# A change to a kernel

A Trainium2 kernel in Tile. Each change is traced through the code before it is run; then its result is given, and at the end why.

## The inputs

From the reference program:

~~~python
D_MODEL = 1024
BATCH = 1
SEQ = 128
DEPTH = 2
DEC_BATCH = 1
DEC_SEQ = 256
PAST_LEN = 128
GRID_W = 64
N_BRANCH = 4
BRANCH_W = 256
RET_HEADS = 4
RET_DK = 64
RET_DV = 64
S5_GROUPS = 16
S5_GROUP_CH = 16
S5_STATE = 64
GLA_HEADS = 4
GLA_DK = 32
GLA_DV = 64
GLA_RANK = 16
GLA_TAU = 16.0
NA_HEADS = 4
NA_DH = 64
NA_WIN_H = 8
NA_WIN_W = 16
D_FF = 4 * D_MODEL
CHUNK = 64
QBLOCK = 128
ROPE_BASE = 10000.0
EPS = 1e-6
IN_SIZES = (RET_HEADS * RET_DK, RET_HEADS * RET_DK, RET_HEADS * RET_DV, RET_HEADS * RET_DV,
            S5_GROUPS * S5_GROUP_CH,
            GLA_HEADS * GLA_DK, GLA_HEADS * GLA_DK, GLA_HEADS * GLA_DV, GLA_HEADS * GLA_DV, 2 * GLA_RANK,
            NA_HEADS * NA_DH, NA_HEADS * NA_DH, NA_HEADS * NA_DH)
D_IN = sum(IN_SIZES)
kernel_name = 'hybrid_diffusion_gated_branch_step'
_first_inputs = setup_inputs
_narrow_inputs = setup_inputs
~~~

The reference program's inputs, by name, type and shape:

~~~text
x_prompt: float32 [1, 128, 1024]
x_sample: float32 [1, 256, 1024]
c: float32 [1, 1024]
cache_na_k: float32 [1, 2, 128, 4, 64]
cache_na_v: float32 [1, 2, 128, 4, 64]
state_ret: float32 [1, 2, 2, 4, 64, 64]
state_s5: float32 [1, 2, 2, 16, 64, 2]
state_gla: float32 [1, 2, 2, 4, 32, 64]
c_ctx: float32 [1024]
w_ada: float32 [2, 1024, 6144]
b_ada: float32 [2, 6144]
g_norm: float32 [2, 4, 1024]
w_in: float32 [2, 1024, 2848]
ret_log_decay: float32 [2, 2, 4]
ret_gn: float32 [2, 256]
s5_lambda_re: float32 [2, 2, 16, 64]
s5_lambda_im: float32 [2, 2, 16, 64]
s5_log_dt: float32 [2, 2, 16]
s5_b_re: float32 [2, 2, 16, 64, 16]
s5_b_im: float32 [2, 2, 16, 64, 16]
s5_c_re: float32 [2, 2, 16, 16, 64]
s5_c_im: float32 [2, 2, 16, 16, 64]
s5_d: float32 [2, 256]
s5_w_glu: float32 [2, 256, 512]
s5_b_glu: float32 [2, 512]
gla_w_gate: float32 [2, 2, 16, 128]
gla_b_gate: float32 [2, 2, 128]
gla_gn: float32 [2, 256]
na_rpb: float32 [2, 4, 15, 31]
w_branch: float32 [2, 4, 256, 1024]
w_merge: float32 [2, 1024, 4096]
b_merge: float32 [2, 4096]
w_out: float32 [2, 1024, 1024]
w_mlp1: float32 [2, 1024, 4096]
w_mlp2: float32 [2, 4096, 1024]
~~~

## The kernel

This version passes the check below. Parts that the changes do not touch are left out, as marked.

~~~python
import math
from contextlib import ExitStack
import numpy as np
import concourse.bacc as bacc
import concourse.bass as bass
from concourse import bass_utils, mybir
from concourse.tile import TileContext
F32 = mybir.dt.float32
F32R = mybir.dt.float32r
I32 = mybir.dt.int32
U8 = mybir.dt.uint8
AF = mybir.ActivationFunctionType
ALU = mybir.AluOpType
ADD, SUB, MUL = ALU.add, ALU.subtract, ALU.mult
D = 1024
NCTX = 128
NLAT = 256
T = NCTX + NLAT
DEPTH = 2
KT = D // 128
FF = 4096
EPS = 1e-6
G = 16
NB = T // 8
GRID_W = 64
_OFF = np.cumsum([0, 256, 256, 256, 256, 256, 128, 128, 256, 256, 32, 256, 256, 256])
O_RQ, O_RK, O_RV, O_RG, O_SU, O_GQ, O_GK, O_GV, O_GG, O_GLR, O_NQ, O_NK, O_NV = [int(o) for o in _OFF[:13]]
C_GN, C_BADA, C_BMRG, C_BGLU, C_RGN, C_GGN, C_GB, C_RLC, C_RLB = 0, 32, 80, 112, 116, 118, 120, 122, 126
NCOL = 134
class Kernel:
    def __init__(self, ctx, tc, d):
        self.tc, self.nc, self.d = tc, tc.nc, d
        ent = ctx.enter_context
        self.sb = ent(tc.tile_pool(name="sb", bufs=1))
        self.ps = ent(tc.tile_pool(name="ps", bufs=1, space=bass.MemoryType.PSUM))
        self.n = 0
        self.stream = []
        self.loaded = []
    def tile(self, tag, shape, dt=F32, bufs=1):
        self.n += 1
        return self.sb.tile(list(shape), dt, tag=tag, name=f"{tag}_{self.n}", bufs=bufs)
    def c1(self, shape=(128, T), dt=F32):
        return self.tile("c1", shape, dt, 6)
    def c3(self, shape, dt=F32):
        return self.tile("c3", shape, dt, 6)
    def mid(self, shape, dt=F32):
        return self.tile("mid", shape, dt, 3)
    def sm(self, shape, dt=F32):
        return self.tile("sm", shape, dt, 12)
    def row(self, tag, dt=F32, shape=(128, 8, T)):
        return self.tile(tag, shape, dt, 1)
    def psum(self, tag, shape, bufs):
        self.n += 1
        return self.ps.tile(list(shape), F32, tag=tag, name=f"{tag}_{self.n}", bufs=bufs)
    def mmps(self, n=T, p=128):
        return self.psum("mm", [p, n], 3)
    def xps(self, n=512, p=128):
        return self.psum("mx", [p, n], 5)
    def split(self, hi, lo, src):
        self.nc.scalar.copy(hi, src)
        self.nc.vector.tensor_tensor(lo, src, hi.bitcast(F32), op=SUB)
    def queue(self, aps):
        self.stream += list(aps)
    def prefetch(self, n):
        nc = self.nc
        while self.stream and len(self.loaded) < n:
            ap = self.stream.pop(0)
            cols = ap.shape[-1]
            wf = self.tile("wf", [128, 1024], bufs=3)
            nc.sync.dma_start(wf[:, :cols], ap)
            wh = self.tile("wh", [128, 1024], F32R, 3)
            wl = self.tile("wl", [128, 1024], F32R, 3)
            self.split(wh[:, :cols], wl[:, :cols], wf[:, :cols])
            self.loaded.append((wh, wl))
    def next_w(self):
        self.prefetch(3)
        return self.loaded.pop(0)
    def mm3(self, out, lh, ll, rh, rl, start, stop):
        mm = self.nc.tensor.matmul
        mm(out, lh, rh, start=start, stop=False)
        mm(out, lh, rl, start=False, stop=False)
        mm(out, ll, rh, start=False, stop=stop)
    def gemm_a(self, out, xs, start=True, stop=True, m=128):
        wh, wl = self.next_w()
        for k, (xh, xl) in enumerate(xs):
            self.mm3(out, wh[:, k * m:(k + 1) * m], wl[:, k * m:(k + 1) * m], xh, xl,
                     start and k == 0, stop and k == len(xs) - 1)
    def load(self, tag, name, shape, dt=F32, eng=None):
        t = self.tile(tag, shape, dt)
        (eng or self.nc.gpsimd).dma_start(t, self.d[name])
        return t
    def constants(self):
# ... lines 93 to 100 left out
        self.gmask = self.tile("gmask", [128, 7, 128], U8)
        nc.scalar.copy(self.gmask, gm)
        self.rope = self.load("rope", "c_rope", [128, 2, NLAT])
        self.ones = self.tile("ones", [128, 128])
        nc.vector.memset(self.ones, 1.0)
        self.sel = self.load("sel", "c_sel", [2, 2, 128], eng=nc.scalar)
        self.negh = self.tile("negh", [128, 12])
        nc.vector.memset(self.negh, -0.5)
        self.glrp = self.tile("glrp", [128, T])
        nc.gpsimd.memset(self.glrp, 0.0)
        self.wgate = self.tile("wgate", [128, 2, 128])
        nc.gpsimd.memset(self.wgate, 0.0)
    def exp_acc(self, out, x, n):
        v = self.nc.vector
        kf, r, p, ki = self.sm([128, n]), self.sm([128, n]), self.sm([128, n]), self.sm([128, n], I32)
        v.tensor_scalar(kf, x, 1.0 / math.log(2.0), 12582912.0, op0=MUL, op1=ADD)
        v.tensor_scalar(kf, kf, 12582912.0, -126.0, op0=SUB, op1=ALU.max)
        v.tensor_scalar(kf, kf, 127.0, None, op0=ALU.min)
        v.scalar_tensor_tensor(r, kf, -0.693359375, x, op0=MUL, op1=ADD)
# ... lines 120 to 127 left out
    def cmul(self, eng, ore, oim, are, aim, bre, bim, shape, neg_im=False):
        m = [self.c1(shape) for _ in range(4)]
        eng.tensor_tensor(m[0], are, bre, op=MUL)
        eng.tensor_tensor(m[1], aim, bim, op=MUL)
        eng.tensor_tensor(m[2], are, bim, op=MUL)
        eng.tensor_tensor(m[3], aim, bre, op=MUL)
        eng.tensor_tensor(ore, m[0], m[1], op=SUB)
        eng.tensor_tensor(oim, m[2], m[3], op=ADD)
        if neg_im:
            eng.tensor_scalar(oim, oim, -1.0, None, op0=MUL)
    def s5_setup(self):
# ... lines 139 to 145 left out
        dt, xr, xi, e = (self.tile(f"s5t{i}", sh) for i in range(4))
# ... lines 147 to 151 left out
        v.tensor_scalar(q, xi, 1.0 / (2 * math.pi), 12582912.0, op0=MUL, op1=ADD)
        v.tensor_scalar(q, q, 12582912.0, None, op0=SUB)
        c1, c2 = 6.28125, 1.93500518798828125e-3
        v.scalar_tensor_tensor(r, q, -c1, xi, op0=MUL, op1=ADD)
# ... lines 156 to 169 left out
        for _ in range(2):
# ... lines 171 to 190 left out
        coef = self.tile("s5coef", [128, 2, n])
# ... lines 192 to 196 left out
        v.tensor_tensor(d2, nr, lim, op=MUL)
        v.tensor_tensor(a1, a1, d2, op=SUB)
        v.tensor_tensor(coef[:, 1], a1, den, op=MUL)
        mu = self.tile("s5mu", [128, 2, 2, n])
# ... lines 201 to 204 left out
        pw = self.tile("s5pw", [128, 2, n, 9])
        pv = self.tile("s5pv", [128, 2, n, 8])
# ... lines 207 to 215 left out
    def s5_tables(self, l, ev, ew):
# ... lines 217 to 233 left out
        for a in range(4):
            vt = self.mid([128, 2, 2, 2, 128])
            for dr in range(2):
                dp = slice(dr * 8 + 2 * a, dr * 8 + 2 * a + 2)
                ldp = slice(l * 16 + dr * 8 + 2 * a, l * 16 + dr * 8 + 2 * a + 2)
                sh = [128, 2, 8, 16]
                vv = self.c3([128, 2, 2, 8, 16])
                self.cmul(ev, vv[:, 0], vv[:, 1],
                          bb[:, 0, dp].unsqueeze(2).to_broadcast(sh), bb[:, 1, dp].unsqueeze(2).to_broadcast(sh),
                          self.s5_pv[:, 0, ldp].unsqueeze(3).to_broadcast(sh),
                          self.s5_pv[:, 1, ldp].unsqueeze(3).to_broadcast(sh), sh)
                ps = self.xps()
                for ri in range(2):
                    for j in range(2):
                        s = 2 * ri + j
                        nc.tensor.transpose(ps[:, s * 128:(s + 1) * 128],
                                            vv[:, ri, j].rearrange("p k h -> p (k h)"), self.ident)
                nc.scalar.copy(vt[:, :, dr], ps.rearrange("p (r j n) -> p r j n", r=2, j=2))
            nc.sync.dma_start(d["s5_vt"][l, a], vt)
        for a in range(4):
            half = a // 2
            w = self.mid([128, 2, 2, 2, 9, 16])
            for dr in range(2):
                dp = slice(dr * 8 + 2 * a, dr * 8 + 2 * a + 2)
                ldp = slice(l * 16 + dr * 8 + 2 * a, l * 16 + dr * 8 + 2 * a + 2)
                sh = [128, 2, 9, 16]
                self.cmul(ew, w[:, 0, dr], w[:, 1, dr],
                          bc[:, 1, 0, dp].unsqueeze(2).to_broadcast(sh), bc[:, 1, 1, dp].unsqueeze(2).to_broadcast(sh),
                          self.s5_pw[:, 0, ldp].unsqueeze(3).to_broadcast(sh),
                          self.s5_pw[:, 1, ldp].unsqueeze(3).to_broadcast(sh), sh, neg_im=True)
            nc.sync.dma_start(d["s5_w"][l, a], w)
            if a % 2 == 0:
                ps = self.xps()
            for j in range(2):
# ... lines 268 to 272 left out
                def wt(ri, dr, lo, hi):
                    return w[:, ri, dr, j, lo:hi].rearrange("p a h -> p (a h)")
                def mm(c, lh, rh, start, stop):
                    nc.tensor.matmul(o[:, c], lh, rh, start=start, stop=stop, tile_position=(0, 32 * pp))
                f, b, z = slice(112, 240), slice(0, 112), slice(112, 128)
                mm(f, lf[0], wt(0, 0, 0, 8), True, False)
                mm(f, lf[1], wt(1, 0, 0, 8), False, False)
                mm(b, lb[0], wt(0, 1, 1, 8), False, False)
                mm(b, lb[1], wt(1, 1, 1, 8), False, False)
                mm(z, lb[0], wt(0, 1, 8, 9), False, False)
                mm(z, lb[1], wt(1, 1, 8, 9), False, True)
            if a % 2 == 1:
                nc.scalar.copy(strip[:, half], ps[:, 0:240])
                nc.vector.tensor_tensor(strip[:, half, 112:128], strip[:, half, 112:128], dg[:, half], op=ADD)
        nc.sync.dma_start(d["s5_strip"][l].rearrange("(a p) n -> p a n", p=128), strip)
    def silu_c(self, outs):
        nc = self.nc
        c, th, s = self.mid([2, D]), self.mid([2, D]), self.mid([2, D])
        nc.scalar.dma_start(c, self.d["c2"])
        nc.scalar.activation(th, c, AF.Tanh, scale=0.5)
        nc.vector.scalar_tensor_tensor(s, th, 1.0, c, op0=ADD, op1=MUL)
        self.cb = outs
        for g in range(2):
            for h in range(2):
                ps = self.xps()
                nc.tensor.matmul(ps, self.sel[:, g], s[:, h * 512:(h + 1) * 512], start=True, stop=True)
                nc.scalar.mul(outs[g][:, h * 512:(h + 1) * 512], ps, 0.5)
    def layer_cols(self, l):
        cols = self.tile("cols", [128, NCOL], bufs=2)
        self.nc.scalar.dma_start(cols, self.d["cols"][l])
        mod = self.tile("mod", [128, 48, 2], bufs=2)
        return cols, mod
    def ada(self, l, cm, first, count):
        nc = self.nc
        cols, mod = cm
        for n in range(first, first + count):
            w = self.tile("wf", [128, D], bufs=3)
            nc.sync.dma_start(w, self.d["w_ada"][l, n])
            for g in range(2):
                o = mod[:, n, g:g + 1]
                j = self.mid([128, D])
                if (2 * n + g) % 3 < 2:
                    nc.vector.scalar_tensor_tensor(j, w, 1.0, self.cb[g], op0=MUL, op1=MUL, accum_out=o)
                else:
                    nc.gpsimd.tensor_tensor(j, w, self.cb[g], op=MUL)
                    nc.scalar.activation(j, j, AF.Copy, accum_out=o)
        fs = slice(first, first + count)
        b = cols[:, C_BADA + first:C_BADA + first + count].unsqueeze(2).to_broadcast([128, count, 2])
        nc.vector.tensor_tensor(mod[:, fs], mod[:, fs], b, op=ADD)
    def mod_scale(self, tag, part, gn, plus1, half):
        v = self.nc.vector
        o = self.tile(tag, [128, 8, 2], bufs=2)
        gb = self.cols[:, C_GN + 8 * gn:C_GN + 8 * gn + 8].unsqueeze(2).to_broadcast([128, 8, 2])
        v.scalar_tensor_tensor(o, self.mod[:, 8 * part:8 * part + 8], 1.0 if plus1 else 0.0, gb, op0=ADD, op1=MUL)
        if half:
            v.tensor_scalar(o, o, 0.5, None, op0=MUL)
        return o
    def sumsq(self, acc, src, scale=1.0):
        sq = self.tile("nacc", [128, T], bufs=2) if acc is None else self.c1()
        self.nc.scalar.activation(sq, src, AF.Square, scale=scale)
        if acc is None:
            return sq
        self.nc.vector.tensor_tensor(acc, acc, sq, op=ADD)
        return acc
    def rstd_rows(self, acc):
        nc = self.nc
        ps = self.xps()
# ... lines 340 to 351 left out
    def apply_norm(self, acc, scale, shift):
# ... lines 353 to 356 left out
        for k in range(KT):
# ... lines 358 to 361 left out
            self.split(hh[:, k], hl[:, k], h)
            hs.append((hh[:, k], hl[:, k]))
        return hs
    def residual(self, m, acc):
        nc = self.nc
        rb = self.rstd_rows(acc)
        acc = None
        for k in range(KT):
            u = self.c1()
            e = (nc.vector, nc.gpsimd) if k % 2 == 0 else (nc.gpsimd, nc.vector)
            e[0].tensor_tensor(u, m[:, k], rb, op=MUL)
            e[1].tensor_tensor(self.x[:, k], self.x[:, k], u, op=ADD)
            acc = self.sumsq(acc, self.x[:, k])
        return acc
    def gate_silu(self, o, hs):
        nc = self.nc
        for i in range(2):
            ps = self.mmps()
            self.gemm_a(ps, hs)
            th = self.c1()
            nc.scalar.activation(th, ps, AF.Tanh, scale=0.5)
            nc.vector.scalar_tensor_tensor(o[:, i], th, 1.0, ps, op0=ADD, op1=MUL)
    def gemm_v(self, o, hs):
        nc = self.nc
        ps = [self.mmps(256) for _ in range(3)]
# ... lines 387 to 397 left out
    def put_branch(self, br, i, y):
        if self.brh is None:
            self.brh, self.brl = self.row("rE", F32R), self.row("rX", F32R)
        self.split(self.brh[:, 2 * br + i], self.brl[:, 2 * br + i], y)
# ... lines 402 to 425 left out
            nc.vector.scalar_tensor_tensor(xc[:, i], xc[:, i], gn[:, i:i + 1], gate[:, i], op0=MUL, op1=MUL)
        for i in range(2):
            self.put_branch(br, i, xc[:, i])
    def s5_in(self, l, hs):
        nc, d = self.nc, self.d
        for half in range(2):
            ps = self.mmps()
            self.gemm_a(ps, hs)
            su = self.c1([128, 8, NB])
            nc.scalar.copy(su.rearrange("p k c -> p c k"), ps.rearrange("p (c k) -> p c k", k=8))
            nc.scalar.dma_start(d["s5_u"][l, half * 128:(half + 1) * 128], su.rearrange("p k c -> p (k c)"))
        self.u8 = self.c3([128, G, NB])
        src = d["s5_u"][l].rearrange("(g h) (k c) -> k h g c", h=16, k=8)
        for k in range(8):
            nc.gpsimd.dma_start(self.u8[16 * k:16 * k + 16], src[k])
    def s5_scan(self, l):
        nc, d, g = self.nc, self.d, self.nc.gpsimd
        vx = self.row("rC", shape=(128, 2, 2, 16, NB))
        vs, xs = vx[:, 0], vx[:, 1]
        for a in range(4):
            vt = self.mid([128, 2, 2, 2, 128])
            nc.sync.dma_start(vt, d["s5_vt"][l, a])
            ps = self.xps()
            pv = ps[:, 0:8 * NB].rearrange("p (j d r c) -> p j d r c", j=2, d=2, r=2)
            for j in range(2):
                for dr in range(2):
                    for ri in range(2):
                        for par in range(2):
                            r = slice(64 * par, 64 * par + 64)
                            nc.tensor.matmul(pv[r, j, dr, ri], vt[:, ri, dr, j, r], self.u8[:, 4 * a + 2 * j + par],
                                             start=True, stop=True)
            for ri in range(2):
                f0, b0 = slice(2 * a, 2 * a + 2), slice(8 + 2 * a, 10 + 2 * a)
                nc.scalar.copy(vs[:, ri, f0], pv[:, :, 0, ri])
                nc.scalar.copy(vs[:, ri, b0, 0:16], pv[:, :, 1, ri, 15::-1])
                nc.scalar.copy(vs[:, ri, b0, 16:48], pv[:, :, 1, ri, 47:15:-1])
        xbd = self.row("rB", shape=(128, 2, 2, 16, NB))
        g.memset(xbd, 0.0)
        fin = self.sm([128, 2, 16])
        ls = slice(l * 16, l * 16 + 16)
        mu = self.s5_mu
        for ri in range(2):
            g.memset(xs[:, ri, :, 0:1], 0.0)
            g.tensor_copy(xs[:, ri, :, 16], self.s5_x0[:, ri, ls])
        for s in range(31):
            ns = 2 if s < 16 else 1
            c0 = slice(s, s + 17, 16) if ns == 2 else slice(16 + s, 17 + s)
            c1 = slice(s + 1, s + 18, 16) if ns == 2 else slice(17 + s, 18 + s)
            sh = [128, 2, 16, ns]
            p, q = self.sm(sh), self.sm(sh)
            xi = xs[:, :, :, c0]
            g.tensor_tensor(p, xi, mu[:, 0, :, ls].unsqueeze(3).to_broadcast(sh), op=MUL)
            for ri in range(2):
                g.tensor_tensor(q[:, ri], xi[:, 1 - ri], mu[:, 1, ri, ls].unsqueeze(2).to_broadcast([128, 16, ns]), op=MUL)
            g.tensor_tensor(p, p, vs[:, :, :, c0], op=ADD)
            if s == 15:
                g.tensor_tensor(fin, p[:, :, :, 0], q[:, :, :, 0], op=ADD)
                g.tensor_tensor(xs[:, :, :, 32], p[:, :, :, 1], q[:, :, :, 1], op=ADD)
            else:
                g.tensor_tensor(xs[:, :, :, c1], p, q, op=ADD)
        nc.gpsimd.dma_start(d["o_s5"][l], fin)
        for par in range(2):
            r = slice(64 * par, 64 * par + 64)
            for ri in range(2):
                nc.scalar.copy(xbd[r, par, ri, 0:8], xs[r, ri, 0:8])
                nc.scalar.copy(xbd[r, par, ri, 8:16, 0:16], xs[r, ri, 8:16, 15::-1])
                nc.scalar.copy(xbd[r, par, ri, 8:16, 16:48], xs[r, ri, 8:16, 47:15:-1])
        self.xbd = xbd
    def s5_out(self, l):
        nc, d = self.nc, self.d
        v = nc.vector
        y = self.c3([128, G, NB])
        ksrc = d["s5_strip"][l].rearrange("(g h) n -> h g n", h=16)
        for pp in range(2):
            mk = self.mid([128, 8, 128])
            for k in range(8):
                nc.sync.dma_start(mk[16 * k:16 * k + 16], ksrc[:, 8 * pp:8 * pp + 8, (7 - k) * 16:(7 - k) * 16 + 128])
            ps = self.xps()
            for aa in range(2):
                w = self.mid([128, 2, 2, 2, 9, 16])
                nc.sync.dma_start(w, d["s5_w"][l, 2 * pp + aa])
                for j in range(2):
                    pair = 4 * pp + 2 * aa + j
                    c = 2 * (2 * aa + j) * NB
                    for par in range(2):
                        nc.tensor.matmul(ps[:, c + par * NB:c + (par + 1) * NB], mk[:, 4 * aa + 2 * j + par],
                                         self.u8[:, 2 * pair + par], start=par == 0, stop=False)
                    for dr in range(2):
                        tt = slice(1, 9) if dr == 0 else slice(0, 8)
                        for ri in range(2):
                            nc.tensor.matmul(ps[:, c:c + 2 * NB], w[:, ri, dr, j, tt].rearrange("p a h -> p (a h)"),
                                             self.xbd[:, :, ri, dr * 8 + pair, :], start=False, stop=dr == 1 and ri == 1)
            nc.scalar.copy(y[:, 8 * pp:8 * pp + 8], ps[:, 0:8 * NB].rearrange("p (g c) -> p g c", c=NB))
        dst = d["s5_y"][l].rearrange("(g h) (k c) -> k h g c", h=16, k=8)
        for k in range(8):
            nc.gpsimd.dma_start(dst[k], y[16 * k:16 * k + 16])
        yt = self.c3([128, 2, T])
        nc.gpsimd.dma_start(yt, d["s5_y"][l].rearrange("(a p) n -> p a n", p=128))
        u = self.c3([128, 2, T])
        v.tensor_tensor(u, yt, yt, op=MUL)
        v.tensor_scalar(u, u, 0.044715, 1.0, op0=MUL, op1=ADD)
        v.tensor_tensor(u, u, yt, op=MUL)
        nc.scalar.activation(u, u, AF.Tanh, scale=math.sqrt(2.0 / math.pi))
        v.scalar_tensor_tensor(u, u, 1.0, yt, op0=ADD, op1=MUL)
        ge = self.c3([128, 2, T])
        for a in range(2):
            nc.scalar.mul(ge[:, a].rearrange("p (c k) -> p k c", k=8), u[:, a].rearrange("p (k c) -> p k c", k=8), 0.5)
        wg = self.mid([128, 2, 512])
        nc.sync.dma_start(wg, d["w_glu"][l])
        for i in range(2):
            pa, pg = self.xps(), self.xps()
            for k in range(2):
                nc.tensor.matmul(pa[:, 0:T], wg[:, k, i * 128:(i + 1) * 128], ge[:, k], start=k == 0, stop=k == 1)
                nc.tensor.matmul(pg[:, 0:T], wg[:, k, 256 + i * 128:256 + (i + 1) * 128], ge[:, k], start=k == 0, stop=k == 1)
            th, a, yb = self.c1(), self.c1(), self.c1()
            nc.scalar.activation(th, pg[:, 0:T], AF.Tanh, scale=0.5, bias=self.bglu_h[:, 2 + i:3 + i])
            nc.scalar.activation(a, pa[:, 0:T], AF.Identity, scale=0.5, bias=self.bglu_h[:, i:i + 1])
            v.scalar_tensor_tensor(yb, th, 1.0, a, op0=ADD, op1=MUL)
            self.put_branch(1, i, yb)
    def gla_in(self, l, hs):
# ... lines 546 to 556 left out
        ps = self.mmps()
        self.gemm_a(ps, hs)
        nc.scalar.mul(self.gq, ps, 32 ** -0.5)
        ps = self.mmps()
        self.gemm_a(ps, hs)
        nc.scalar.copy(self.gk, ps)
        ps = self.mmps(T, 32)
        self.gemm_a(ps, hs, m=32)
# ... lines 565 to 580 left out
        for dr in range(2):
            nc.vector.tensor_tensor(la[:, dr, :, 1:129], la[:, dr, :, 1:129],
                                    az[:, dr].rearrange("p (a b) -> p a b", b=128), op=SUB)
        nc.vector.tensor_tensor_scan(cum, rs, la.rearrange("p a b c -> p (a b c)"), 0.0, MUL, ADD)
    def gla_mix(self, l):
        nc = self.nc
        V, P = nc.vector, nc.gpsimd
# ... lines 588 to 593 left out
        cols = [slice(0, 128), slice(0, 128), slice(128, 256)]
        def grams(kx, dst):
            for i in range(3):
                ps = self.xps()
                nc.tensor.matmul(ps, kx[:, i * 128:(i + 1) * 128], qbd[:, :, i * 128:(i + 1) * 128], start=True, stop=True)
                dst(i, ps.rearrange("p (h n) -> p h n", n=128))
        for h in range(4):
            r = slice(32 * h, 32 * h + 32)
            nc.scalar.copy(qbd[r, h], q[r])
        grams(k, lambda i, ps: nc.scalar.mul(st[:, i, :, cols[i]], ps, 2.0))
        for lv in range(7):
            s = 1 << lv
            nb = 64 // s
            sh = [128, 3, nb, s]
            ex = self.c3([128, 2, T])
            e5 = ex.rearrange("p a (i b f s) -> p a i b f s", i=3, f=2, s=s)
            fi = cum[:, 0, :, 1:129].rearrange("p i (b f s) -> p i b f s", f=2, s=s)
            eb = cum[:, 1, :, 0:128].rearrange("p i (b f s) -> p i b f s", f=2, s=s)
            fm = fi[:, :, :, 0, s - 1:s].to_broadcast(sh)
            em = eb[:, :, :, 1, 0:1].to_broadcast(sh)
            P.tensor_tensor(e5[:, 0, :, :, 0], fm, fi[:, :, :, 0], op=SUB)
            P.tensor_tensor(e5[:, 0, :, :, 1], eb[:, :, :, 1], em, op=SUB)
            P.tensor_tensor(e5[:, 1, :, :, 1], fi[:, :, :, 1], fm, op=SUB)
            P.tensor_tensor(e5[:, 1, :, :, 0], em, eb[:, :, :, 0], op=SUB)
            nc.scalar.activation(ex, ex, AF.Exp, scale=1.0 / 16.0)
            kx = self.c1()
            V.tensor_tensor(kx, k, ex[:, 0], op=MUL)
            for h in range(4):
                r = slice(32 * h, 32 * h + 32)
                V.tensor_tensor(qbd[r, h], q[r], ex[r, 1], op=MUL)
            mk = self.gmask[:, lv].unsqueeze(1).to_broadcast([128, 4, 128])
            grams(kx, lambda i, ps: V.copy_predicated(st[:, i, :, cols[i]], mk, ps))
        sh = [128, 3, 128]
        fi, eb = cum[:, 0, :, 1:129], cum[:, 1, :, 0:128]
        fe = cum[:, 0, :, 128:129].to_broadcast(sh)
        ee = cum[:, 1, :, 128:129].to_broadcast(sh)
        kf, qf = self.c3([128, 2, T]), self.c3([128, 2, T])
        P.tensor_tensor(kf[:, 0].rearrange("p (i s) -> p i s", i=3), fe, fi, op=SUB)
        P.tensor_copy(kf[:, 1].rearrange("p (i s) -> p i s", i=3), eb)
        P.tensor_copy(qf[:, 0].rearrange("p (i s) -> p i s", i=3), fi)
        P.tensor_tensor(qf[:, 1].rearrange("p (i s) -> p i s", i=3), ee, eb, op=SUB)
        nc.scalar.activation(kf, kf, AF.Exp, scale=1.0 / 16.0)
        nc.scalar.activation(qf, qf, AF.Exp, scale=1.0 / 16.0)
        V.tensor_tensor(kf, kf, k.unsqueeze(1).to_broadcast([128, 2, T]), op=MUL)
        V.tensor_tensor(qf, qf, q.unsqueeze(1).to_broadcast([128, 2, T]), op=MUL)
# ... lines 639 to 676 left out
    def ret_table(self, l):
        nc = self.nc
        v = nc.vector
        delta = self.c3([128, 2, 384])
        nc.gpsimd.dma_start(delta, self.d["c_delta"])
        self.rdt = self.row("rA", shape=(128, 4, 384))
        for h in range(4):
            b = [self.cols[:, C_RLB + 4 * dr + h:C_RLB + 4 * dr + h + 1] for dr in range(2)]
            u = self.c1()
            v.tensor_scalar(u, delta[:, 0], b[0], None, op0=MUL)
            v.scalar_tensor_tensor(u, delta[:, 1], b[1], u, op0=MUL, op1=ADD)
            nc.scalar.activation(self.rdt[:, h], u, AF.Exp)
            v.tensor_tensor(self.rdt[:, h, 128:256], self.rdt[:, h, 128:256], self.ident, op=ADD)
    def ret_in(self, hs):
        nc = self.nc
        ft = self.row("rD", shape=(128, 3072))
        f = [ft[:, i * 768:(i + 1) * 768] for i in range(4)]
        self.rq, self.rk = (a.rearrange("p (a n) -> p a n", a=2) for a in f[0:2])
        self.rv = f[2].rearrange("p (a n) -> p a n", a=3)
        self.rg = f[3].rearrange("p (a n) -> p a n", a=2)
        for dst, sc in ((self.rq, 1.0), (self.rk, 0.125)):
            for pr in range(2):
                ps = self.mmps()
                self.gemm_a(ps, hs)
                raw = dst[:, pr]
                nc.scalar.mul(raw, ps, sc)
                pp = self.xps()
                nc.tensor.matmul(pp[:, 0:NLAT], self.perm, raw[:, NCTX:T], start=True, stop=True)
                m, c = self.c1([128, NLAT]), self.c1([128, NLAT])
                nc.vector.tensor_tensor(m, pp[:, 0:NLAT], self.rope[:, 1], op=MUL)
                nc.gpsimd.tensor_tensor(c, raw[:, NCTX:T], self.rope[:, 0], op=MUL)
                nc.vector.tensor_tensor(raw[:, NCTX:T], c, m, op=ADD)
        self.gemm_v(self.rv, hs)
        self.gate_silu(self.rg, hs)
    def ret_mix(self, l):
        nc = self.nc
        V = nc.vector
        v, q, k = self.rv, self.rq, self.rk
        s0 = self.mid([128, 2, 2, 128])
        nc.gpsimd.dma_start(s0, self.d["st_ret"][l])
        updn = self.c3([128, 2, 257])
        nc.gpsimd.dma_start(updn, self.d["c_updn"])
        sc = self.c3([128, 4, 128])
        for par in range(2):
            r = slice(64 * par, 64 * par + 64)
            ps = self.xps(256)
            for pr in range(2):
                nc.tensor.matmul(ps[:, pr * 128:(pr + 1) * 128], k[r, pr, 0:NCTX], q[r, pr, 0:NCTX], start=True, stop=True)
            V.tensor_tensor(sc[:, par::2], ps.rearrange("p (h n) -> p h n", n=128), self.rdt[:, par::2, 128:256], op=MUL)
        sout = self.c1([128, 2, 2, 64])
        o = self.c3([128, 2, T])
        for pr in range(2):
            lg = [self.cols[:, C_RLC + 2 * dr + pr:C_RLC + 2 * dr + pr + 1] for dr in range(2)]
            tb = self.c3([128, 768])
            qt = tb[:, 0:512].rearrange("p (d n) -> p d n", d=2)
            kt = tb[:, 512:768].rearrange("p (d n) -> p d n", d=2)
            nc.scalar.activation(qt[:, 0], updn[:, 0, 1:257], AF.Exp, scale=lg[0])
            nc.scalar.activation(qt[:, 1], updn[:, 1, 0:256], AF.Exp, scale=lg[1])
            nc.scalar.activation(kt[:, 0], updn[:, 1, 129:257], AF.Exp, scale=lg[0])
            nc.scalar.activation(kt[:, 1], updn[:, 0, 0:128], AF.Exp, scale=lg[1])
            nc.gpsimd.tensor_tensor(qt, qt, q[:, pr, NCTX:T].unsqueeze(1).to_broadcast([128, 2, NLAT]), op=MUL)
            nc.gpsimd.tensor_tensor(kt, kt, k[:, pr, 0:NCTX].unsqueeze(1).to_broadcast([128, 2, NCTX]), op=MUL)
            for dr in range(2):
                ps = self.xps(128)
                nc.tensor.transpose(ps, kt[:, dr], self.ident)
                kx = self.c1([128, 128])
                nc.scalar.copy(kx, ps)
                ps = self.xps(128)
                nc.tensor.matmul(ps, kx, v[:, 0, pr * 128:(pr + 1) * 128], start=True, stop=True)
                for par in range(2):
                    r = slice(64 * par, 64 * par + 64)
                    nc.scalar.copy(sout[r, pr, dr], ps[r, 64 * par:64 * par + 64])
            po = self.xps()
            for dr in range(2):
                nc.tensor.matmul(po[:, 128:384], s0[:, pr, dr], qt[:, dr], start=dr == 0, stop=False)
            for par in range(2):
                h = 2 * pr + par
                r = slice(64 * par, 64 * par + 64)
                ps = self.xps()
                for n, i in enumerate((2, 1)):
                    nc.tensor.matmul(ps[:, n * 256:(n + 1) * 256], k[r, pr, i * 128:(i + 1) * 128], q[r, pr, NCTX:T],
                                     start=True, stop=True)
                sl = self.c3([128, 2, NLAT])
                for n in range(2):
                    V.tensor_tensor(sl[:, n], ps[:, n * 256:(n + 1) * 256], self.rdt[:, h, n * 128:n * 128 + 256], op=MUL)
                hv = v[:, :, h * 64:(h + 1) * 64]
                nc.tensor.matmul(po[r, 0:128], hv[:, 0], sc[:, h], start=False, stop=False)
                nc.tensor.matmul(po[r, 128:384], hv[:, 2], sl[:, 0], start=False, stop=False)
                nc.tensor.matmul(po[r, 128:384], hv[:, 1], sl[:, 1], start=False, stop=True)
            nc.scalar.copy(o[:, pr], po[:, 0:T])
        nc.gpsimd.dma_start(self.d["o_ret"][l], sout)
        self.head_norm(o, self.rg, self.rgn_h, 0)
    def na_in(self, l, hs):
        nc = self.nc
        self.nk = self.tile("fa", [128, 2, 512])
        fb = self.tile("fb", [128, 1536])
# ... lines 773 to 786 left out
    def softmax(self, s):
        nc = self.nc
        mx, sm, rs = self.sm([128, 1]), self.sm([128, 1]), self.sm([128, 1])
        nc.vector.tensor_reduce(mx, s, axis=mybir.AxisListType.X, op=ALU.max, negate=True)
        nc.scalar.activation(s, s, AF.Exp, bias=mx, accum_out=sm)
        nc.vector.reciprocal(rs, sm)
        nc.vector.tensor_scalar(s, s, rs, None, op0=MUL)
    def na_mix(self, l):
        nc = self.nc
        V = nc.vector
        q, k, v = self.nq, self.nk, self.nv
        cv = self.sm_cv = self.tile("cv", [128, 256])
        nc.gpsimd.dma_start(cv, self.d["na_v"][l])
        for pr in range(2):
            bias = self.mid([128, 2, 2, 256])
            nc.gpsimd.dma_start(bias, self.d["na_bias"][l, pr])
            po = self.xps()
            for par in range(2):
                h = 2 * pr + par
                r = slice(64 * par, 64 * par + 64)
                pT = self.c3([128, 768])
                ps = self.xps()
                nc.tensor.matmul(ps[:, 0:128], q[r, pr, 0:128], k[r, pr, 0:128], start=True, stop=True)
                s = self.c1([128, 128])
                nc.scalar.copy(s, ps[:, 0:128])
                self.softmax(s)
                pt = self.xps()
                nc.tensor.transpose(pt[:, 0:128], s, self.ident)
                pc = self.c1([128, 128])
                nc.scalar.copy(pc, pt[:, 0:128])
                nc.tensor.matmul(po[r, 0:128], v[:, 0, h * 64:(h + 1) * 64], pc, start=True, stop=True)
                p3 = pT.rearrange("p (a n) -> p a n", a=3)
                for i in range(2):
                    ps = self.xps()
                    nc.tensor.matmul(ps[:, 0:384], q[r, pr, 128 * (i + 1):128 * (i + 2)], k[r, pr, 128:512], start=True, stop=True)
                    s = self.c1()
                    V.tensor_tensor(s[:, 0:256], ps[:, 0:256], bias[:, par, i], op=ADD)
                    nc.scalar.copy(s[:, 256:384], ps[:, 256:384])
                    self.softmax(s)
                    pt = self.xps()
                    for j in range(3):
                        nc.tensor.transpose(pt[:, j * 128:(j + 1) * 128], s[:, j * 128:(j + 1) * 128], self.ident)
                    nc.scalar.copy(p3[:, :, i * 128:(i + 1) * 128], pt[:, 0:384].rearrange("p (a b) -> p a b", b=128))
                for j in range(3):
                    lv = v[:, 1 + j, h * 64:(h + 1) * 64] if j < 2 else cv[:, h * 64:(h + 1) * 64]
                    nc.tensor.matmul(po[r, 128:384], lv, p3[:, j], start=j == 0, stop=j == 2)
            y = self.c1()
            nc.scalar.copy(y, po[:, 0:T])
            self.put_branch(3, pr, y)
    def gates(self, tag, j, hs):
        nc = self.nc
        gt = self.row(tag)
        for e in range(2):
            for n in range(4):
                ps = self.mmps()
                self.gemm_a(ps, hs)
                c = n * 8 + 2 * j + e
                nc.scalar.activation(gt[:, e * 4 + n], ps, AF.Tanh, scale=0.5, bias=self.bmrg_h[:, c:c + 1])
        return gt
    def up(self, dt, gt, mgh, mgl):
        nc = self.nc
        wh, wl = self.next_w()
        us = []
        for n in range(4):
            ps = self.mmps()
            for k in range(2):
                ws = slice((2 * n + k) * 128, (2 * n + k + 1) * 128)
                self.mm3(ps, wh[:, ws], wl[:, ws], self.brh[:, 2 * n + k], self.brl[:, 2 * n + k], k == 0, k == 1)
            u = self.c1()
            nc.vector.scalar_tensor_tensor(u, gt[:, (dt % 2) * 4 + n], 1.0, ps, op0=ADD, op1=MUL)
            us.append(u)
        nc.gpsimd.tensor_tensor(us[0], us[0], us[1], op=ADD)
        nc.gpsimd.tensor_tensor(us[2], us[2], us[3], op=ADD)
        nc.vector.tensor_tensor(us[0], us[0], us[2], op=ADD)
        self.split(mgh[:, dt], mgl[:, dt], us[0])
    def scaled_out(self, m, k, src, gain, scale, acc):
        nc = self.nc
        acc = self.sumsq(acc, src, scale)
        for g, cs in ((0, slice(0, NCTX)), (1, slice(NCTX, T))):
            nc.scalar.activation(m[:, k, cs], src[:, cs], AF.Copy, scale=gain[:, k, g:g + 1])
        return acc
    def layer(self, l, hook):
# ... lines 869 to 873 left out
        self.ggn_h = self._half("ggh", C_GGN, 2)
        a1 = self.mod_scale("ma1", 1, 0, True, False)
        hs = self.apply_norm(self.acc, a1, self.mod[:, 0:8])
        hook("norm1")
        self.s5_in(l, hs)
        self.gla_in(l, hs)
        self.gemm_v(self.gv, hs)
        self.gate_silu(self.gg, hs)
        self.s5_scan(l)
        self.brh, self.brl = None, None
        self.na_in(l, hs)
        self.gla_mix(l)
        self.s5_out(l)
        self.na_mix(l)
        self.ret_in(hs)
        self.ret_table(l)
        self.ret_mix(l)
        hook("mix")
        gt0 = self.gates("rC", 0, hs)
        gt1 = self.gates("rD", 1, hs)
        mgh, mgl = self.row("rA", F32R), self.row("rB", F32R)
        self.up(0, gt0, mgh, mgl)
        self.up(1, gt0, mgh, mgl)
        gt2 = self.gates("rC", 2, hs)
        self.up(2, gt1, mgh, mgl)
        self.up(3, gt1, mgh, mgl)
        gt3 = self.gates("rD", 3, hs)
        self.up(4, gt2, mgh, mgl)
        self.up(5, gt2, mgh, mgl)
        self.up(6, gt3, mgh, mgl)
        self.up(7, gt3, mgh, mgl)
        self.x = self.row("rX")
        for k in range(KT):
            nc.sync.dma_start(self.x[:, k], d["x"][k] if l == 0 else d["x_mid"][k])
        g1 = self.mod_scale("mg1", 2, 1, False, True)
        m = self.row("rE")
        acc = None
        mg = [(mgh[:, k], mgl[:, k]) for k in range(KT)]
        for k in range(KT):
            ps = self.mmps()
            self.gemm_a(ps, mg)
            acc = self.scaled_out(m, k, ps, g1, 0.5, acc)
        acc = self.residual(m, acc)
        a2 = self.mod_scale("ma2", 4, 2, True, False)
        hs = self.apply_norm(acc, a2, self.mod[:, 24:32])
        hook("norm3")
        g2 = self.mod_scale("mg2", 5, 3, False, False)
        f = self.row("rE")
        acc = None
        for half in range(2):
            hid = [self.row(t, F32R) for t in ("rA", "rB", "rC", "rD")]
            hh = [(hid[i // 8][:, i % 8], hid[2 + i // 8][:, i % 8]) for i in range(16)]
            for i in range(16):
                ps = self.mmps()
                self.gemm_a(ps, hs)
                rl, sq = self.c1(), self.c1()
                nc.scalar.activation(rl, ps, AF.Relu)
                nc.scalar.activation(sq, rl, AF.Square)
                self.split(hh[i][0], hh[i][1], sq)
                hook("mlp")
            for k in range(KT):
                ps = self.mmps()
                self.gemm_a(ps, hh[0:8], stop=False)
                self.gemm_a(ps, hh[8:16], start=False)
                if half == 0:
                    nc.scalar.copy(f[:, k], ps)
                else:
                    nc.vector.tensor_tensor(f[:, k], f[:, k], ps, op=ADD)
                    acc = self.sumsq(acc, f[:, k])
                    for g, cs in ((0, slice(0, NCTX)), (1, slice(NCTX, T))):
                        nc.scalar.activation(f[:, k, cs], f[:, k, cs], AF.Copy, scale=g2[:, k, g:g + 1])
                hook("mlp")
        self.acc = self.residual(f, acc)
        for k in range(KT):
            nc.sync.dma_start((d["x_mid"] if l < DEPTH - 1 else d["o_x"])[k], self.x[:, k])
    def _half(self, tag, c, n):
        o = self.tile(tag, [128, n], bufs=2)
        self.nc.vector.tensor_scalar(o, self.cols[:, c:c + n], 0.5, None, op0=MUL)
        return o
    def weights(self, l):
        d = self.d
        out = list(d["w_in"][l, i] for i in range(22))
        out.insert(4, d["w_glr"][l])
        mrg = [d["w_merge"][l, i] for i in range(32)]
        br = [d["w_branch"][l, i] for i in range(8)]
        out += mrg[0:16] + br[0:2] + mrg[16:24] + br[2:4] + mrg[24:32] + br[4:8]
        out += [d["w_out"][l, i] for i in range(8)]
        for half in range(2):
            out += [d["w_mlp1"][l, half * 16 + i] for i in range(16)]
            out += [d["w_mlp2"][l, half, k, s] for k in range(8) for s in range(2)]
        return out
    def run(self):
        nc, d = self.nc, self.d
        self.wq = [None] * DEPTH
        self.constants()
        cb = self.row("rD", shape=(128, 2, D))
        self.silu_c([cb[:, 0], cb[:, 1]])
        cm = [self.layer_cols(l) for l in range(DEPTH)]
        self.x = self.row("rX")
        for k in range(KT):
            nc.scalar.dma_start(self.x[:, k], d["x"][k])
        self.ada(0, cm[0], 0, 16)
        acc = None
        for k in range(KT):
            acc = self.sumsq(acc, self.x[:, k])
        self.acc = acc
        self.s5_setup()
        for l in range(DEPTH):
            self.stream += self.weights(l)
        for l in range(DEPTH):
            self.cols, self.mod = cm[l]
            todo = []
            def hook(where):
                if l == 0 and where == "norm1":
                    self.s5_tables(0, nc.vector, nc.gpsimd)
                    self.ada(0, cm[0], 16, 32)
                if l == 0 and where == "norm3":
                    todo.extend(range(48))
                    self.silu_c([self.tile("fa", [128, D]), self.tile("fb", [128, 1536])[:, 0:D]])
                if l == 0 and where == "mlp" and todo:
                    n = todo.pop(0)
                    self.ada(1, cm[1], n, 1)
                    if n == 16:
                        self.s5_tables(1, nc.gpsimd, nc.gpsimd)
            self.layer(l, hook)
def body(tc, d):
    with ExitStack() as ctx:
        dram = ctx.enter_context(tc.tile_pool(name="dram", bufs=1, space=bass.MemoryType.DRAM))
        for k, s in SCRATCH.items():
            d[k] = dram.tile(list(s), F32, tag=k, name=k)
        Kernel(ctx, tc, d).run()
def _blocks(w):
    k, n = w.shape
    return np.ascontiguousarray(w.reshape(k // 128, 128, n // 128, 128).transpose(2, 1, 0, 3)).reshape(n // 128, 128, k)
def _consts():
    f = np.float32
    c = {}
    eye = np.eye(128, dtype=f)
# ... lines 1012 to 1016 left out
    fr = np.arange(128)
    part = np.where(fr % 32 < 16, fr + 16, fr - 16)
    perm[part, fr] = 1.0
    c["c_perm"] = perm
    t = np.arange(NLAT)
    inv = (10000.0 ** (-np.arange(16, dtype=f) / 16)).astype(f)
    pos = np.where((fr % 64 < 32)[:, None], (t // GRID_W)[None], (t % GRID_W)[None]).astype(f)
    ang = pos * inv[fr % 16][:, None]
    sgn = np.where(fr % 32 < 16, -1.0, 1.0).astype(f)
    c["c_rope"] = np.ascontiguousarray(np.stack([np.cos(ang), np.sin(ang) * sgn[:, None]], 1).astype(f))
    x = np.arange(384)[None] - 128 - np.arange(128)[:, None]
# ... lines 1028 to 1040 left out
def _bias_index():
    t = np.arange(NLAT)
    r, c = t // GRID_W, t % GRID_W
    cs = np.clip(c - 8, 0, GRID_W - 16)
    ok = (c[None] >= cs[:, None]) & (c[None] < cs[:, None] + 16)
    ri = r[None] - r[:, None] + 7
    ci = np.clip(c[None] - c[:, None] + 15, 0, 30)
    return np.where(ok, ri * 31 + ci, 15 * 31)
def layout(i):
    f = np.float32
# ... lines 1051 to 1055 left out
    L = DEPTH
    def colz(v):
        return v.reshape(-1, 128).T
# ... lines 1059 to 1072 left out
    def tok(w):
        return w.reshape(2, 4, 128, 256).transpose(0, 2, 1, 3).reshape(2, 128, 1024)
    def wi(l, o, n):
        return i["w_in"][l][:, o:o + n]
    win = []
    for l in range(L):
        fm = lambda o, n: list(_blocks(np.ascontiguousarray(wi(l, o, n))))
        tm = lambda o: list(tok(np.ascontiguousarray(wi(l, o, 256))))
        win.append(np.stack(fm(O_SU, 256) + fm(O_GQ, 128) + fm(O_GK, 128) + tm(O_GV) + fm(O_GG, 256)
                            + fm(O_NQ, 256) + fm(O_NK, 256) + tm(O_NV)
                            + fm(O_RQ, 256) + fm(O_RK, 256) + tm(O_RV) + fm(O_RG, 256)))
    a["w_in"] = np.stack(win)
    a["w_glr"] = np.stack([np.ascontiguousarray(
# ... lines 1086 to 1098 left out
    def st(v):
        return v.reshape(L, 2, 8, 2, 64).transpose(3, 4, 0, 1, 2).reshape(128, L * 16)
# ... lines 1101 to 1131 left out
OUTS = {
# ... lines 1133 to 1135 left out
SCRATCH = {
    "x_mid": (KT, 128, T), "s5_u": (DEPTH, 256, T), "s5_y": (DEPTH, 256, T), "s5_strip": (DEPTH, 256, 240),
    "s5_vt": (DEPTH, 4, 128, 2, 2, 2, 128), "s5_w": (DEPTH, 4, 128, 2, 2, 2, 9, 16),
}
def unlayout(r):
    y = r["o_x"].reshape(D, T).T
    nk = r["o_nk"].transpose(0, 3, 2, 1).reshape(DEPTH, NCTX, 4, 64)
    nv = r["o_nv"].reshape(DEPTH, NCTX, 4, 64)
    ret = r["o_ret"].reshape(DEPTH, 2, 64, 2, 2, 64).transpose(0, 4, 3, 1, 2, 5).reshape(DEPTH, 2, 4, 64, 64)
    s5 = r["o_s5"].reshape(DEPTH, 2, 64, 2, 2, 8).transpose(0, 4, 5, 1, 2, 3).reshape(DEPTH, 2, 16, 64, 2)
    gl = r["o_gla"].reshape(DEPTH, 2, 4, 32, 4, 64)
    gl = np.stack([gl[:, :, h, :, h] for h in range(4)], 2)
    c = np.ascontiguousarray
    return (c(y[None, :NCTX]), c(y[None, NCTX:]), c(nk[None]), c(nv[None]), c(ret[None]), c(s5[None]), c(gl[None]))
def kernel(**inputs):
    a = layout(inputs)
    nc = bacc.Bacc("TRN2", target_bir_lowering=False, num_devices=1)
    d = {}
    for k, v in a.items():
        d[k] = nc.dram_tensor(k, list(v.shape), mybir.dt.from_np(v.dtype), kind="ExternalInput").ap()
    for k, s in OUTS.items():
        d[k] = nc.dram_tensor(k, list(s), F32, kind="ExternalOutput").ap()
# ... lines 1158 to 1164 left out
~~~

## The check

Each version is built for the chip and then run in the instruction-level simulator with its race detector on. The run must end, and the outputs must be finite and agree with the reference within bounds. A version can fail by a data race, a semaphore race, a deadlock, NaN or inf, wrong values, a read of memory that it has not written, or a refusal by the build. The simulator fills memory that was never written with NaN and refuses most reads of bytes that still belong to an earlier tile. Tile gives a tile its slot at its first write; tiles of one tag take their slots in the order in which the code first writes them, while other ready work may be reordered; a deadlock over slots is found when the kernel is built.

## Change 1, to the kernel above

~~~diff
--- before.py
+++ after.py
@@ -36,6 +36,7 @@
         self.n = 0
         self.stream = []
         self.loaded = []
+        self.background = []
     def tile(self, tag, shape, dt=F32, bufs=1):
         self.n += 1
         return self.sb.tile(list(shape), dt, tag=tag, name=f"{tag}_{self.n}", bufs=bufs)
@@ -74,7 +75,17 @@
             self.loaded.append((wh, wl))
     def next_w(self):
         self.prefetch(3)
+        self.step()
         return self.loaded.pop(0)
+    def step(self):
+        while self.background:
+            try:
+                return next(self.background[0])
+            except StopIteration:
+                self.background.pop(0)
+    def drain(self, job):
+        while job in self.background:
+            self.step()
     def mm3(self, out, lh, ll, rh, rl, start, stop):
         mm = self.nc.tensor.matmul
         mm(out, lh, rh, start=start, stop=False)
@@ -250,6 +261,7 @@
                                             vv[:, ri, j].rearrange("p k h -> p (k h)"), self.ident)
                 nc.scalar.copy(vt[:, :, dr], ps.rearrange("p (r j n) -> p r j n", r=2, j=2))
             nc.sync.dma_start(d["s5_vt"][l, a], vt)
+            yield
         for a in range(4):
             half = a // 2
             w = self.mid([128, 2, 2, 2, 9, 16])
@@ -284,6 +296,7 @@
             if a % 2 == 1:
                 nc.scalar.copy(strip[:, half], ps[:, 0:240])
                 nc.vector.tensor_tensor(strip[:, half, 112:128], strip[:, half, 112:128], dg[:, half], op=ADD)
+            yield
         nc.sync.dma_start(d["s5_strip"][l].rearrange("(a p) n -> p a n", p=128), strip)
     def silu_c(self, outs):
         nc = self.nc
@@ -316,6 +329,7 @@
                 else:
                     nc.gpsimd.tensor_tensor(j, w, self.cb[g], op=MUL)
                     nc.scalar.activation(j, j, AF.Copy, accum_out=o)
+            yield
         fs = slice(first, first + count)
         b = cols[:, C_BADA + first:C_BADA + first + count].unsqueeze(2).to_broadcast([128, count, 2])
         nc.vector.tensor_tensor(mod[:, fs], mod[:, fs], b, op=ADD)
@@ -437,7 +451,7 @@
         self.u8 = self.c3([128, G, NB])
         src = d["s5_u"][l].rearrange("(g h) (k c) -> k h g c", h=16, k=8)
         for k in range(8):
-            nc.gpsimd.dma_start(self.u8[16 * k:16 * k + 16], src[k])
+            nc.sync.dma_start(self.u8[16 * k:16 * k + 16], src[k])
     def s5_scan(self, l):
         nc, d, g = self.nc, self.d, self.nc.gpsimd
         vx = self.row("rC", shape=(128, 2, 2, 16, NB))
@@ -518,9 +532,9 @@
             nc.scalar.copy(y[:, 8 * pp:8 * pp + 8], ps[:, 0:8 * NB].rearrange("p (g c) -> p g c", c=NB))
         dst = d["s5_y"][l].rearrange("(g h) (k c) -> k h g c", h=16, k=8)
         for k in range(8):
-            nc.gpsimd.dma_start(dst[k], y[16 * k:16 * k + 16])
+            nc.sync.dma_start(dst[k], y[16 * k:16 * k + 16])
         yt = self.c3([128, 2, T])
-        nc.gpsimd.dma_start(yt, d["s5_y"][l].rearrange("(a p) n -> p a n", p=128))
+        nc.sync.dma_start(yt, d["s5_y"][l].rearrange("(a p) n -> p a n", p=128))
         u = self.c3([128, 2, T])
         v.tensor_tensor(u, yt, yt, op=MUL)
         v.tensor_scalar(u, u, 0.044715, 1.0, op0=MUL, op1=ADD)
@@ -611,10 +625,10 @@
             eb = cum[:, 1, :, 0:128].rearrange("p i (b f s) -> p i b f s", f=2, s=s)
             fm = fi[:, :, :, 0, s - 1:s].to_broadcast(sh)
             em = eb[:, :, :, 1, 0:1].to_broadcast(sh)
-            P.tensor_tensor(e5[:, 0, :, :, 0], fm, fi[:, :, :, 0], op=SUB)
-            P.tensor_tensor(e5[:, 0, :, :, 1], eb[:, :, :, 1], em, op=SUB)
-            P.tensor_tensor(e5[:, 1, :, :, 1], fi[:, :, :, 1], fm, op=SUB)
-            P.tensor_tensor(e5[:, 1, :, :, 0], em, eb[:, :, :, 0], op=SUB)
+            V.tensor_tensor(e5[:, 0, :, :, 0], fm, fi[:, :, :, 0], op=SUB)
+            V.tensor_tensor(e5[:, 0, :, :, 1], eb[:, :, :, 1], em, op=SUB)
+            V.tensor_tensor(e5[:, 1, :, :, 1], fi[:, :, :, 1], fm, op=SUB)
+            V.tensor_tensor(e5[:, 1, :, :, 0], em, eb[:, :, :, 0], op=SUB)
             nc.scalar.activation(ex, ex, AF.Exp, scale=1.0 / 16.0)
             kx = self.c1()
             V.tensor_tensor(kx, k, ex[:, 0], op=MUL)
@@ -902,6 +916,7 @@
         self.up(5, gt2, mgh, mgl)
         self.up(6, gt3, mgh, mgl)
         self.up(7, gt3, mgh, mgl)
+        hook("out")
         self.x = self.row("rX")
         for k in range(KT):
             nc.sync.dma_start(self.x[:, k], d["x"][k] if l == 0 else d["x_mid"][k])
@@ -930,7 +945,6 @@
                 nc.scalar.activation(rl, ps, AF.Relu)
                 nc.scalar.activation(sq, rl, AF.Square)
                 self.split(hh[i][0], hh[i][1], sq)
-                hook("mlp")
             for k in range(KT):
                 ps = self.mmps()
                 self.gemm_a(ps, hh[0:8], stop=False)
@@ -942,7 +956,7 @@
                     acc = self.sumsq(acc, f[:, k])
                     for g, cs in ((0, slice(0, NCTX)), (1, slice(NCTX, T))):
                         nc.scalar.activation(f[:, k, cs], f[:, k, cs], AF.Copy, scale=g2[:, k, g:g + 1])
-                hook("mlp")
+        hook("end")
         self.acc = self.residual(f, acc)
         for k in range(KT):
             nc.sync.dma_start((d["x_mid"] if l < DEPTH - 1 else d["o_x"])[k], self.x[:, k])
@@ -972,7 +986,8 @@
         self.x = self.row("rX")
         for k in range(KT):
             nc.scalar.dma_start(self.x[:, k], d["x"][k])
-        self.ada(0, cm[0], 0, 16)
+        for _ in self.ada(0, cm[0], 0, 16):
+            pass
         acc = None
         for k in range(KT):
             acc = self.sumsq(acc, self.x[:, k])
@@ -982,19 +997,21 @@
             self.stream += self.weights(l)
         for l in range(DEPTH):
             self.cols, self.mod = cm[l]
-            todo = []
             def hook(where):
                 if l == 0 and where == "norm1":
-                    self.s5_tables(0, nc.vector, nc.gpsimd)
-                    self.ada(0, cm[0], 16, 32)
+                    for _ in self.s5_tables(0, nc.vector, nc.gpsimd):
+                        pass
+                    self.background.append(self.ada(0, cm[0], 16, 32))
+                if l == 0 and where == "out":
+                    while self.background:
+                        self.step()
                 if l == 0 and where == "norm3":
-                    todo.extend(range(48))
                     self.silu_c([self.tile("fa", [128, D]), self.tile("fb", [128, 1536])[:, 0:D]])
-                if l == 0 and where == "mlp" and todo:
-                    n = todo.pop(0)
-                    self.ada(1, cm[1], n, 1)
-                    if n == 16:
-                        self.s5_tables(1, nc.gpsimd, nc.gpsimd)
+                    self.background.append(self.ada(1, cm[1], 0, 48))
+                    self.background.append(self.s5_tables(1, nc.gpsimd, nc.gpsimd))
+                if l == 0 and where == "end":
+                    while self.background:
+                        self.step()
             self.layer(l, hook)
 def body(tc, d):
     with ExitStack() as ctx:
~~~

### Trace

**1. The hunks in order.**
- `__init__`: adds the Python list `self.background`.
- `next_w`: one `self.step()` between `prefetch(3)` and the pop. `step` advances the first generator, and `drain` has no caller.
- `s5_tables`: yields after each `s5_vt` store and after each pass of the second `a` loop. On the printed lines, tags `mid`, `c1`, `c3`, `mx`.
- `ada`: yields after each `n`. Tags `wf` (3), `mid` (3); reads `self.cb`.
- `s5_in`, `s5_out`: ten-odd SBUF/DRAM transfers move from gpsimd to sync.
- `gla_mix`: four subtractions into `ex` move from gpsimd to vector.
- `layer`: adds hooks "out" and "end", removes both "mlp" hooks.
- `run`: first `ada` is exhausted by a loop. `ada(0, cm[0], 16, 32)` becomes background from norm1, and `ada(1, ..., 0, 48)` plus `s5_tables(1)` from norm3. "out" and "end" empty the list.

**2. Do the generators run at all?** A function containing `yield` does nothing until advanced. The call in `run` is looped over with `for _ in`, and so is `s5_tables(0)`. The others sit in `background`, advanced by `next(self.background[0])`. On StopIteration the job is popped and the `while` moves on, so the tail of `ada` (the bias addition) executes. No call is lost.

**3. Is `mod` complete before use?** In layer 0, `a1` and `self.mod[:, 0:8]` need columns 0 to 15, made by the looped call in `run`. Columns 16 to 47 are first read by `mod_scale("mg1", 2, ...)`, after `hook("out")` has emptied the list. Layer 1 columns are finished by "end". This closes on those two hooks.

**4. The queue moves.** The `u8` load, the `dst[k]` store and the `yt` load have the same addresses and dtype as before, and are plain F32 copies. The Trainium skill's DMA page gives SP simple loads and stores. It also warns that the same queue does not order a read after a write. The DRAM buffers are tiles of the `dram` pool (`dram.tile(...)` in `body`), so the dependency of `yt` on the eight stores is tracked per tile and waited on by semaphore. Nothing is found there.

**5. The vector subtractions.** `fm`, `em`, `fi`, `eb` and `e5` are F32 views starting at partition 0, two SBUF inputs in one quadrant, and the output is in SBUF. `cum` is already written by `tensor_tensor_scan` on vector, with the dependency kept by Tile. These operands are legal.

**6. The second background pair.** Layer 0's MLP makes 2·(16 + 16) = 64 `next_w` calls. `ada(1)` takes 48 yields and `s5_tables(1)` 8, so both end within the 64 calls. The `ps` opened at `a % 2 == 0` is held over one yield, but the printed MLP code takes only `mm`, not `mx`. Its `self.cb` lies in `fa` and `fb`, whose next printed writer is layer 1's `na_in`, after "end". The lines that allocate `bb`, `bc`, `strip` and `dg` are left out, and no guess is made about them.

**7. Which buffer does the first background `ada` read?** `run` has `cb = self.row("rD", shape=(128, 2, D))`, and `silu_c` stores those views with `self.cb = outs`. `row` gives one slot: `self.tile(tag, shape, dt, 1)`. Previously all 32 passes ran inside `hook("norm1")`. Question: does anything take `rD` before the 32 passes are over now?

`ret_in` has `ft = self.row("rD", shape=(128, 3072))`. Weights consumed before it, from `weights` and `win`: su 2, gq 1, gk 1, glr 1, gv 2, gg 2, nq 2, nk 2, nv 2 = 15. One `next_w` per weight makes one step, so passes 1 to 15 (n = 16 to 30) are written by then. Call 16 is the first gemm of `ret_in`. It issues pass 16, and then `nc.scalar.mul(raw, ps, sc)` is the first write of `ft`. Passes 17 to 32 (n = 32 to 47) are coded after that, and each still reads `self.cb[g]`, the old `rD` tile. Even all 23 weights of `w_in` and `w_glr` are fewer than 32, so a miscount in a left-out function would not move this.

**8. What does Tile do with it?** The release of `cb` depends on all its accessors, the last being pass 32. So `scalar.mul` on `ft` must wait for pass 32. Could the scheduler simply run passes 17 to 32 ahead of it? Only if those passes need nothing behind the blocked write. They take `wf` slots, in coded order with the weights.

Call 1 loads W1, W2, W3 and then A1. Each later call n loads W(n+2) and then A(n). The order near call 16 is W18, A16, W19, A17, W20, A18, W21, A19, W22, A20, W23, A21, W24, A22, and onward to W34, A32.

**9. Hand run with `ft` blocked.**
- Gemms 16, 17 and 18 (rq0, rq1, rk0) fill the three `mm` slots. Their evacuations all write `ft`, so none is freed, and gemm 19 cannot start.
- `wh`/`wl` have three slots. W16 to W18 are consumed; W19, W20 and W21 then occupy them. W19 is not released without gemm 19.
- W22 is loaded into a `wf` slot, but its `split` has no `wh` slot. A20 goes through another slot and frees it.
- W23 takes the second slot, A21 passes through the third, and W24 takes the third.
- A22 has no `wf` slot. Those held by W22, W23 and W24 await splits, which await W19's gemm, which awaits an `mm` slot, which awaits the `ft` write, which awaits A32.

A22 is before A32 in the same tag, so A32 is unreachable. The cycle closes: `ft` → A32 → A22 → `wf` → `wh` → `mm` → `ft`.

**10. Can reordering escape it?** First writes within `wf`, `wh` and `mm` follow code order, and `rD` has a single slot. No choice among other ready work frees any member of the ring. `hook("out")` comes later and changes nothing, since the write of `ft` precedes it.

**11. Weighing.** The queue moves, the vector subtractions and the completeness of `mod` hold on the printed lines. The late reads of `cb` do not yield stale values, because the slot is withheld until the old readers are done. Instead the slot ring of step 9 stands on every schedule. The forecast is a deadlock over slots, found while the kernel is being built.

Verdict before the run: it deadlocks (chance of passing: 4 in 100).

### Result

The version deadlocked.

~~~text
DeadlockException: Deadlock detected!
Tile rD_625_2493 (needed by I-2532, InstActivation from kernel.py::716) is waiting for a slot of tag 'rD' of pool 'sb' (bufs=1); all of that tag's slots are held by rD_13_93.
Tile mm_656_2631 (needed by I-2645, InstMatmult from kernel.py::91) is waiting for a slot of tag 'mm' of pool 'ps' (bufs=3); all of that tag's slots are held by mm_626_2494, mm_636_2540, mm_646_2586.
Tile rX_992_4501 (needed by I-4502, InstDMACopy from kernel.py::922) is waiting for a slot of tag 'rX' of pool 'sb' (bufs=1); all of that tag's slots are held by rX_514_2128.
Tile wh_670_2682 (needed by I-2684, InstTensorCopy from kernel.py::61) is waiting for a slot of tag 'wh' of pool 'sb' (bufs=3); all of that tag's slots are held by wh_638_2543, wh_648_2589, wh_658_2634.
Tile wf_685_2787 (needed by I-2788, InstDMACopy from kernel.py::323) is waiting for a slot of tag 'wf' of pool 'sb' (bufs=3); all of that tag's slots are held by wf_669_2680, wf_675_2729, wf_682_2781.
If the tiles on a line above must be live at the same time, raise bufs= for their tag or give some of them another tag.
  line 1175, in kernel: with TileContext(nc) as tc:
~~~

## Trying a fix

Steps 7 to 9 found this ring: rD_13_93 is `cb`, rD_625_2493 is `ft`, mm_626 to mm_646 are gemms 16 to 18, and wf_685_2787 is a blocked `ada` load. The "out" emptying must come before `self.ret_in(hs)`, the next taker of `rD`.

~~~diff
--- before.py
+++ after.py
@@ -900,4 +900,5 @@
         self.s5_out(l)
         self.na_mix(l)
+        hook("out")
         self.ret_in(hs)
         self.ret_table(l)
@@ -917,5 +918,4 @@
         self.up(6, gt3, mgh, mgl)
         self.up(7, gt3, mgh, mgl)
-        hook("out")
         self.x = self.row("rX")
         for k in range(KT):
~~~

Passes 1 to 15 stay interleaved; 16 to 32 and the bias addition now precede the first write of `ft`, so no reader of `cb` waits behind it. They need `wf` and `mid`, whose earlier holders do not depend on `ft`. The `mg1` columns are still ready. The remaining risk is a hidden fault in the second background pair, where left-out allocations of `s5_tables` now span MLP gemms. Passing is likelier than not. Chance of passing: 80 in 100.

The patched version passed the check.

The run confirms the forecast under the check; the patched version was not run on a chip. The patch cures the fault: passes 16 to 32 are coded before `ft`, so `rD` can be released. It gives up spreading those passes over `ret_in` and the gemms after it, and keeps the rest of the change. A tag of its own for `cb` is another place, though the SBUF room is not shown.

## Why change 1 failed

Tile's slot rule decides the case: a tile takes its slot at its first write, and tiles of one tag are first written in code order, as the check section states. A reader of the old tile may therefore not depend on work behind the next first write in a one-slot tag. In the first kernel, `hook("norm1")` issued all 32 passes at once, well before `ret_in`.

On a chip. The build stops while the instructions are being ordered, so no program exists and nothing reaches a chip.

The trace in hindsight. The forecast was right. Steps 7 to 9 decided it, and they hold: the count of 15 weights stands, and the message bears out the ring.

Step 6 left the allocations in `s5_tables` open, and the patched version keeps that background job.

To carry over. When work that reads a tile is spread over later calls, count the calls before the tile that must take its slot is first written; in a one-slot tag that is the next tile of the tag. If reads remain, check whether they need slots (here `wf`) or data that wait behind that write.
